# A change to a kernel

A Trainium2 kernel in Tile. Each change is traced through the code before it is run; then its result is given, and at the end why.

## The inputs

From the reference program:

~~~python
D_MODEL = 1024
BATCH = 1
SEQ = 1024
DEPTH = 1
HEAD_DIM = 64
RWKV_HEADS = 8
RWKV_WIDTH = RWKV_HEADS * HEAD_DIM
ATT_HEADS = 8
ATT_WIDTH = ATT_HEADS * HEAD_DIM
IDX_HEADS = 8
IDX_DIM = 64
DECAY_RANK = 64
AAA_RANK = 64
GATE_RANK = 128
MAX_TOPK = 256
Q_BLOCK = 128
ROPE_THETA = 10000.0
D_FF = ((8 * D_MODEL // 3 + 255) // 256) * 256
NORM_EPS = 1e-6
LNX_EPS = 64e-5
RWKV_COLS = 3 * RWKV_WIDTH + DECAY_RANK + AAA_RANK + GATE_RANK
ATT_COLS = 3 * ATT_WIDTH
IDX_COLS = IDX_HEADS * IDX_DIM + IDX_DIM + IDX_HEADS
GATE_COLS = 2 * D_MODEL
IN_COLS = RWKV_COLS + ATT_COLS + IDX_COLS + GATE_COLS
kernel_name = "hybrid_rwkv7_dsa_gated_block"
_drawn_inputs = setup_inputs
def setup_inputs(seed: int = 0) -> dict:
    key = jax.random.key(seed)
    ks = jax.random.split(key, 24)
    nrm = lambda k, shape, s: jax.random.normal(k, shape, jnp.float32) * s
    return {
        "x": jax.random.normal(ks[0], (BATCH, SEQ, D_MODEL), jnp.float32),
        "norm1_g": 1.0 + nrm(ks[1], (D_MODEL,), 0.05),
        "w_in": nrm(ks[2], (D_MODEL, IN_COLS), D_MODEL ** -0.5),
        "tshift_mu": jax.random.uniform(ks[3], (RWKV_COLS,), jnp.float32),
        "w_decay_up": nrm(ks[4], (DECAY_RANK, RWKV_WIDTH), 0.5 * DECAY_RANK ** -0.5),
        "w0": nrm(ks[5], (RWKV_WIDTH,), 0.5),
        "a_up": nrm(ks[6], (AAA_RANK, RWKV_WIDTH), 0.5 * AAA_RANK ** -0.5),
        "a0": nrm(ks[7], (RWKV_WIDTH,), 0.5),
        "g_up": nrm(ks[8], (GATE_RANK, RWKV_WIDTH), GATE_RANK ** -0.5),
        "k_k": 0.85 + nrm(ks[9], (RWKV_WIDTH,), 0.05),
        "k_a": 1.0 + nrm(ks[10], (RWKV_WIDTH,), 0.05),
        "r_k": nrm(ks[11], (RWKV_HEADS, HEAD_DIM), 0.1),
        "lnx_g": 1.0 + nrm(ks[12], (RWKV_WIDTH,), 0.05),
        "lnx_b": nrm(ks[13], (RWKV_WIDTH,), 0.01),
        "w_o_rwkv": nrm(ks[14], (RWKV_WIDTH, D_MODEL), RWKV_WIDTH ** -0.5),
        "w_o_att": nrm(ks[15], (ATT_WIDTH, D_MODEL), ATT_WIDTH ** -0.5),
        "w_out": nrm(ks[16], (D_MODEL, D_MODEL), D_MODEL ** -0.5),
        "norm2_g": 1.0 + nrm(ks[17], (D_MODEL,), 0.05),
        "w_ffn_in": nrm(ks[18], (D_MODEL, 2 * D_FF), D_MODEL ** -0.5),
        "w_ffn_out": nrm(ks[19], (D_FF, D_MODEL), D_FF ** -0.5),
        "normf_g": 1.0 + nrm(ks[20], (D_MODEL,), 0.05),
    }
def setup_inputs(seed=0):
    import zlib
    import numpy as np
    out = dict(_drawn_inputs(seed))
    spreads = {}
    factors = {'w_decay_up': 2.862, 'k_k': 50.771, 'k_a': 2.728, 'lnx_g': 3.531, 'lnx_b': 25.071}
    for name, (base, spread) in spreads.items():
        noise = np.random.default_rng([zlib.crc32(name.encode()), seed]).standard_normal(out[name].shape)
        drawn = base * np.exp(spread * noise) if base else spread * noise
        out[name] = __import__('jax').numpy.asarray(drawn.astype(out[name].dtype))
    for name, factor in factors.items():
        out[name] = (out[name] * factor).astype(out[name].dtype)
    return out
~~~

## The kernel

This version passes the check below. Parts that the changes do not touch are left out, as marked.

~~~python
import math
from collections import deque
from contextlib import ExitStack, nullcontext
import numpy as np
import concourse.bass as bass
import concourse.tile as tile
from concourse import mybir
from concourse._compat import with_exitstack
F32 = mybir.dt.float32
F32R = mybir.dt.float32r
BF16 = mybir.dt.bfloat16
I32 = mybir.dt.int32
I16 = mybir.dt.int16
U16 = mybir.dt.uint16
I8 = mybir.dt.int8
AF = mybir.ActivationFunctionType
ALU = mybir.AluOpType
AX = mybir.AxisListType
D = 1024
S = 1024
# ... lines 21 to 26 stand in the diff
BIG = 1.0e30
CT_R, CT_K, CT_V, CT_WA, CT_GD = 0, 4, 8, 12, 13
CT_Q, CT_AK, CT_AV = 14, 18, 22
CT_IQ, CT_IK = 26, 30
CT_GA, CT_GB = 31, 39
NCT = 47
P_N1, P_N2, P_NF, P_MU, P_W0, P_A0, P_KK, P_KA, P_LG, P_LB, P_RK = 0, 8, 16, 24, 38, 42, 46, 50, 54, 58, 62
NPAR = 66
K_ID, K_ONE, K_CAUS = range(3)
@with_exitstack
def block_kernel(ctx: ExitStack, tc: tile.TileContext, ins: dict, outT: bass.AP, outR: bass.AP, stop=None, dbg=None):
    nc = tc.nc
    V, A, G, T, SY = nc.vector, nc.scalar, nc.gpsimd, nc.tensor, nc.sync
    cp = ctx.enter_context(tc.tile_pool(name="cp", bufs=1))
    wp = ctx.enter_context(tc.tile_pool(name="wp", bufs=2))
    tp = ctx.enter_context(tc.tile_pool(name="tp", bufs=4))
    dp = ctx.enter_context(tc.tile_pool(name="dp", bufs=1, space=bass.MemoryType.DRAM))
    psA = ctx.enter_context(tc.tile_pool(name="psA", bufs=3, space=bass.MemoryType.PSUM))
    psM = ctx.enter_context(tc.tile_pool(name="psM", bufs=5, space=bass.MemoryType.PSUM))
    par = cp.tile([128, NPAR], F32, name="par")
# ... lines 47 to 49 left out
    state = cp.tile([128, 4, 64], F32, tag="S", name="S", bufs=2)
    G.dma_start(kc, ins["consts"][:, 0:2, :])
    ident, ones = kc[:, K_ID, :], kc[:, K_ONE, :]
    A.dma_start(par, ins["params"])
    V.tensor_scalar(omu, par[:, P_MU:P_MU + 14], -1.0, 1.0, op0=ALU.mult, op1=ALU.add)
    hb = cp.tile([128, 16], F32, name="hb")
    V.tensor_scalar(hb[:, 0:8], par[:, P_W0:P_W0 + 8], 0.5, None, op0=ALU.mult)
    V.tensor_scalar(hb[:, 8:12], par[:, P_KA:P_KA + 4], 0.5, None, op0=ALU.mult)
    V.tensor_scalar(hb[:, 12:16], par[:, P_KA:P_KA + 4], -0.5, 1.0, op0=ALU.mult, op1=ALU.add)
    mhalf = cp.tile([128, 16], F32, name="mhalf")
    V.memset(mhalf, -0.5)
    widx = cp.tile([128, 8, 8], F32, name="widx")
    halo = cp.tile([128, 14], F32, name="halo")
    smp = ctx.enter_context(tc.tile_pool(name="smp", bufs=1, side="right"))
    smp.tile([128, 48], F32, name="edge")
    def scratch(name, shape):
        return [dp.tile(shape, F32, name=f"{name}{h}") for h in range(2)]
    d_rw = {ct: dp.tile([n, 128, S], F32, name=f"d_rw{ct}")
            for ct, n in ((CT_R, 4), (CT_K, 4), (CT_V, 4), (CT_WA, 1), (CT_GD, 1))}
    d_q = scratch("d_q", [2, 8, 64, HT])
    d_k = scratch("d_k", [4, 4, 64, HT])
    d_v = scratch("d_v", [4, 128, HT])
    d_iq = scratch("d_iq", [2, 8, 64, HT])
# ... lines 73 to 78 stand in the diff
    d_bs = [dp.tile([2, 4, 256], F32, name=f"d_bs{q}") for q in range(4)]
    d_n = [dp.tile([64, 32, 32], F32, name=f"d_n{q}") for q in range(4)]
    d_w = [dp.tile([64, 32, 32], F32, name=f"d_w{q}") for q in range(4)]
    def acc():
        return psA.tile([128, HT], F32, tag="acc", name="acc")
    def mix():
        return psM.tile([128, HT], F32, tag="mix", name="mix")
    def tmp():
        return tp.tile([128, HT], F32, tag="tmp", name="tmp")
    def split(hi, lo, x):
        A.activation(hi, x, AF.Copy)
        V.tensor_tensor(lo, x, hi.bitcast(F32), op=ALU.subtract)
    wq = [SY]
    def raw_weights(src, nk=8):
        st = wp.tile([128, nk, 128], F32, tag="wst", name="wst", bufs=3)
        wq[0].dma_start(st, src)
        return st
    def weights(src, nk=8, rush=True, st=None, pool=None):
        with tc.high_priority() if rush else nullcontext():
            if st is None:
                st = raw_weights(src, nk)
            hi, lo = ((pool or wp).tile([128, nk, 128], F32R, tag=tag, name=tag, bufs=8 if pool else None)
                      for tag in ("whi", "wlo"))
            split(hi, lo, st)
        return hi, lo
    def mm3(ps, w, act, nk=8, wk=0, ak=0, tok=None):
        whi, wlo = w
        ahi, alo = act
        tok = slice(0, HT) if tok is None else tok
        for k in range(nk):
            T.matmul(ps, whi[:, wk + k, :], ahi[:, ak + k, tok], start=k == 0, stop=False)
            T.matmul(ps, whi[:, wk + k, :], alo[:, ak + k, tok], start=False, stop=False)
            if k % 2:
                yield 4
        for k in range(nk):
            T.matmul(ps, wlo[:, wk + k, :], ahi[:, ak + k, tok], start=False, stop=k == nk - 1)
            if k % 4 == 3 or k == nk - 1:
                yield k % 4 + 1
    def mm3_last(pss, ws, act, nk, tok=slice(0, HT), within=False):
        ahi, alo = act
        def terms(i, ks, js=range(3)):
            ps, (whi, wlo) = pss[i], ws[i]
            for j in js:
                w, a = ((whi, ahi), (wlo, ahi), (whi, alo))[j]
                for k in ks:
                    T.matmul(ps, w[:, k, :], a[:, k, tok], start=k == 0 and j == 0, stop=k == nk - 1 and j == 2)
                yield len(ks)
        n = len(pss) - within
        for i in range(n):
            yield from terms(i, range(nk - 1))
        if within:
            yield from terms(n, range(nk - 1), range(2))
        for i in range(n):
            yield from terms(i, range(nk - 1, nk))
        if within:
            yield from terms(n, range(nk - 1), (2,))
            yield from terms(n, range(nk - 1, nk))
    fill = deque()
    credit = [0]
    def pump(n):
        credit[0] += n
        while credit[0] > 0 and fill:
            try:
                credit[0] -= abs(next(fill[0]))
            except StopIteration:
                fill.popleft()
        if not fill:
            credit[0] = 0
    beside = [None]
    def ticks(n, m):
        for i in range(m):
            pump(n * (i + 1) // m - n * i // m)
            next(beside[0], None)
    def run(*gens):
        for g in gens:
            for _ in g:
                pass
    def run_over(gen):
        for n in gen:
            if n < 0:
                pump(-n)
    def blend(a, b, n, m):
        a, b = iter(a), iter(b)
        while a is not None or b is not None:
            for _ in range(n):
                if a is not None:
                    y = next(a, None)
                    if y is None:
# ... lines 167 to 169 left out
            for _ in range(m):
                if b is not None:
                    y = next(b, None)
                    if y is None:
# ... lines 174 to 176 left out
    def act_tiles(pool, tag, tags=None):
        hi, lo = ((tags or (f"{tag}hi", f"{tag}lo"))[i] for i in range(2))
        return (pool.tile([128, 8, HT], F32R, tag=hi, name=f"{tag}hi"),
                pool.tile([128, 8, HT], F32R, tag=lo, name=f"{tag}lo"))
    def opened(side, name, **kw):
        stack = ExitStack()
        return stack, stack.enter_context(tc.tile_pool(name=name, bufs=1, side=side, reuse_waits="tile", **kw))
    class Rms:
        def __init__(self, h, tok=slice(0, HT)):
            self.h, self.tok, self.n = h, tok, (tok.stop - tok.start) // 128
            self.acc = tp.tile([128, HT], F32, tag="sacc", name="sacc", bufs=2)
        def add(self, k):
            n = 128 * self.n
            if k == 0:
                A.activation(self.acc[:, :n], self.h[:, 0, self.tok], AF.Square)
            else:
                sq = tmp()
                A.activation(sq[:, :n], self.h[:, k, self.tok], AF.Square)
                V.tensor_tensor(self.acc[:, :n], self.acc[:, :n], sq[:, :n], op=ALU.add)
        def columns(self, rs2=None):
            ss, n = mix(), self.n
            for t in range(n):
                T.matmul(ss[:, 2 * t:2 * t + 2], self.acc[:, t * 128:(t + 1) * 128], ones[:, 0:2],
                         start=True, stop=True)
            rs = cp.tile([128, 4], F32, tag="rs", name="rs", bufs=1)
            V.tensor_scalar(rs[:, :n], ss[:, 0:2 * n:2], 1.0 / D, 1e-6, op0=ALU.mult, op1=ALU.add)
            if rs2 is None:
                rs2 = cp.tile([128, 4], F32, tag="rs2", name="rs2", bufs=1)
            G.tensor_tensor(rs2[:, :n], rs[:, :n], mhalf[:, :n], op=ALU.pow)
            self.rs2 = rs2
        def spread(self):
            rb = mix()
# ... lines 209 to 212 left out
        def row(self):
            rb = self.spread()
            row = tp.tile([128, HT], F32, tag="sacc", name="row", bufs=2)
            A.activation(row, rb, AF.Copy)
            return row
    def gsplit(hi, lo, x, gcol):
        g = par[:, gcol:gcol + 1]
        A.activation(hi, x, AF.Copy, scale=g)
        V.scalar_tensor_tensor(lo, x, g, hi.bitcast(F32), op0=ALU.mult, op1=ALU.subtract)
    def load_x(half, h, js):
        src = ins["xT"][:, half * HT:(half + 1) * HT].rearrange("(k p) t -> p k t", p=128)
        for j in js:
            SY.dma_start(h[:, j, :], src[:, j, :])
    rows = [None, None]
    def proj(ct, us, out, off=0):
        w = weights(ins["w_in"][ct])
        for half, u in enumerate(us):
            ps = acc()
            o = off if half == 0 else 0
            yield from mm3(ps[:, :HT - o], w, u, tok=slice(o, HT))
            out(half, ps)
    def stage(pool, dt=F32):
        return pool.tile([128, 2, HT], dt, tag="stg", name="stg", bufs=2)
    def shifted(st, half, ct, x):
        mu = par[:, P_MU + ct:P_MU + ct + 1]
        s, y = st[:, half, :], tmp()
        V.tensor_tensor(y, x, rows[half], op=ALU.mult)
        A.activation(s, y, AF.Copy, scale=omu[:, ct:ct + 1])
# ... lines 241 to 247 left out
    def proj_rwkv(us, pj, groups):
        for g0, n in groups:
            for j in range(n):
                st = stage(pj)
# ... lines 252 to 258 left out
    def rope_a(cs, ps, half, off=0, scale=1.0):
        n, t0 = HT - off, half * HT + off
# ... lines 261 to 264 left out
    def rope_b(cs, ps, ab, pj, dst, half, off=0, scale=1.0):
        n, t0 = HT - off, half * HT + off
        for i, op in ((1, ALU.subtract), (0, ALU.add)):
# ... lines 268 to 270 left out
            st = stage(pj, F32R)
# ... lines 272 to 275 left out
    def proj_rope(ct, us, pj, cs, dst, scale=1.0, off=0, acc=acc):
        wa, wb = weights(ins["w_in"][ct]), weights(ins["w_in"][ct + 1])
        for half, u in enumerate(us):
# ... lines 279 to 294 left out
    def first(us, xp, pj, cp2, cs):
# ... lines 296 to 303 left out
        ws = [tuple(wp.tile([128, 8, 128], F32R, tag=tag, name=tag) for tag in ("whi", "wlo")) for _ in range(2)]
        sqs, raws = [], []
        for half, h in enumerate(hs):
# ... lines 307 to 328 left out
            raw = cp2.tile([128, HT], F32, tag=f"raw{half}", name="raw")
# ... lines 330 to 333 left out
        def scale(half):
# ... lines 335 to 338 left out
        def shift():
            st = stage(pj)
# ... lines 341 to 361 left out
        for half, o in enumerate((off, 0)):
# ... lines 363 to 369 left out
        for half in range(2):
# ... lines 371 to 378 left out
    def proj_v(us, pj):
        def flip(raw, half, j):
# ... lines 381 to 383 left out
            st = stage(pj)
            for t in range(4):
                A.activation(st[:, 0, t * 128:(t + 1) * 128], pt[:, t * 128:(t + 1) * 128], AF.Copy,
                             scale=rsk[:, half, t:t + 1])
# ... lines 388 to 390 left out
        for j in range(4):
            def out(half, ps):
                if len(prev) > 1:
                    flip(*prev.pop(0))
                raw = tmp()
# ... lines 396 to 440 left out
    def rwkv(half, p, consts, ready=None):
        cmask, wup, gup, rmask, ind, ind16 = consts
        def t4(tag, shape=(128, 4, 256)):
            return p.tile(list(shape), F32, tag=tag, name=tag)
        for q in range(2 * half, 2 * half + 2):
# ... lines 446 to 496 left out
            AR = p.tile([128, 4, 4, 2, 64], F32, tag="AR", name="AR")
            sq = AR.rearrange("p c n s t -> p (c n s t)")[:, 0:1024].rearrange("p (c t) -> p c t", c=4)
# ... lines 499 to 552 left out
            for c in range(2):
                s2 = slice(2 * c, 2 * c + 2)
# ... lines 555 to 668 left out
            def finish(pr, yc, y2):
                pt = mix()
                pg = mix()
# ... lines 672 to 691 left out
            for pr in range(2):
                yb = p.tile([128, 2, 512], F32, tag=("P", "x6")[pr], name="yb")
                yc, y2 = yb[:, 0, :], yb[:, 1, :]
                for pa in range(2):
                    c = 2 * pr + pa
                    at = [(pa ^ x, 64 - 64 * (pa ^ x), 64 * (pa ^ x)) for x in range(2)]
                    st = sref[0]
# ... lines 699 to 768 left out
    def masks(bp, p):
        caus = p.tile([128, 128], F32, name="caus")
        bias, kept = {}, {}
        for b in range(8):
            n = (b + 1) * 128
            if b in LATE:
                kept[b] = bp.tile([128, n], F32, name=f"kept{b}")
# ... lines 776 to 818 left out
        V.tensor_scalar(t, si, 31, 0x7fffffff, op0=ALU.arith_shift_right, op1=ALU.bitwise_and)
        V.tensor_tensor(si, si, t, op=ALU.bitwise_xor)
    def select(p, xs, order, nv, bias, junk, junka, scratch):
# ... lines 822 to 853 left out
        V.tensor_tensor(top, z, sgn, op=ALU.mult)
# ... lines 855 to 863 left out
        V.tensor_scalar(z, sgn, 32767.5, None, op0=ALU.mult)
# ... lines 865 to 867 left out
        V.tensor_tensor(low, z, sgn, op=ALU.mult)
        V.tensor_scalar(neg, low, -1.0, None, op0=ALU.mult)
        for i, b in enumerate(order):
# ... lines 871 to 881 left out
            A.activation(bias[b], eq, AF.Copy, scale=BIG, bias=-BIG)
            yield 2
    def attend(half, p, bias):
        blocks, nk = blocks_of[half], (half + 1) * HT
        def load(hp, behind=None):
            eng = G
            k = p.tile([128, 2, 2, nk], F32R, tag="k", name="k", bufs=2)
            if behind is not None:
# ... lines 890 to 895 left out
            v = p.tile([128, nk // 128, 128], F32, tag="v", name="v", bufs=2)
# ... lines 897 to 900 left out
        def load_q(hp, part):
            q = p.tile([128, 2, 256], F32R, tag="q", name="q", bufs=2 + 2 * half)
# ... lines 903 to 905 left out
            kqv[hp][1].append(q)
        def logits(hp, bi, e, kqv, sm):
# ... lines 908 to 910 left out
            L = p.tile([128, nk], F32, tag="L", name="L", bufs=4)
            mx = smp.tile([128, 2], F32, tag="mx", name="mx", bufs=4)
            last = -NEG
            for ci, (c, w) in enumerate(pieces(n)):
                ps = mix()
# ... lines 916 to 921 left out
            A.activation(L[:, :n], L[:, :n], AF.Exp, scale=-1.0, bias=last, accum_out=sm[:, bi, e:e + 1])
            return L
        def turn(bi, L):
            b, pts = blocks[bi], []
            for c in range(0, b + 1, 4):
                w = min(4, b + 1 - c)
                ps = mix()
                for j in range(w):
                    T.transpose(ps[:, j * 128:(j + 1) * 128], L[:, (c + j) * 128:(c + j + 1) * 128], ident)
                pt = p.tile([128, 4, 128], F32, tag="pt", name="pt", bufs=4 + 4 * half)
                A.activation(pt[:, :w, :], ps[:, :w * 128].rearrange("p (j t) -> p j t", j=w), AF.Copy)
                pts.append(pt)
# ... lines 934 to 940 left out
        def close1(sm):
            ri = smp.tile([128, 2, 4], F32, tag="ri", name="ri", bufs=2)
            V.reciprocal(ri.rearrange("p e b -> p b e"), sm)
            return ri
        def close2(ri, py, hp):
            pb, rb = mix(), None
            if half == 0:
# ... lines 948 to 951 left out
                rb = tmp()
                A.activation(rb, pb, AF.Copy)
# ... lines 954 to 956 left out
            rt = tmp()
            A.activation(rt[0:8, 0:128], pb[0:8, 0:128], AF.Copy)
            A.activation(y, py, AF.Copy)
            SY.dma_start(d_s[hp].rearrange("e (b t) -> (e b) t", b=4), rt[0:8, 0:128])
            return None, y
        def close3(x, hp):
            rb = tmp()
            for e in range(2):
                SY.dma_start(rb[64 * e:64 * e + 64, :], d_s[hp][e].partition_broadcast(64))
            return rb, x[1]
        def close4(x, hp):
            rb, y = x
            V.tensor_tensor(rb, y, rb, op=ALU.mult)
            SY.dma_start(d_yb[half][hp], rb)
        def close(closing):
            step, hp, x = closing.pop()
            if step == 2:
                closing.append((3 if half else 4, hp, close2(x, pys[hp], hp)))
            elif step == 3:
                closing.append((4, hp, close3(x, hp)))
            else:
                close4(x, hp)
# ... lines 979 to 981 left out
        for i in range(len(units) + 2):
            if i < len(units):
# ... lines 984 to 992 left out
                if bi == 0:
                    sms[hp] = smp.tile([128, 4, 2], F32, tag="sm", name="sm", bufs=3)
                Ls[i] = []
            for e in range(2):
                if i < len(units):
                    Ls[i].append(logits(hp, bi, e, kqv[hp], sms[hp]))
                    yield 5 if half else (bi + 3) // 2
                if 0 <= i - 1 < len(units):
                    ptss.setdefault(i - 1, []).append(turn(units[i - 1][1], Ls[i - 1][e]))
                    yield 4 if half else (units[i - 1][1] + 3) // 2
            if i >= 2:
                hp2, bi2 = units[i - 2]
                if bi2 == 0:
                    pys[hp2] = mix()
# ... lines 1007 to 1010 left out
                if bi2 == 3:
                    closing.append((2, hp2, ri))
                elif closing:
                    close(closing)
        while closing:
            yield -6
            close(closing)
    def merge(half, zp, zs):
        yt = yhi, ylo = act_tiles(zp, "y", ("s0", "s1"))
        mt = act_tiles(zp, "m", ("s2", "s3"))
        for j in range(8):
            t = ylo[:, j, :].bitcast(F32)
            SY.dma_start(t, (d_ya if j < 4 else d_yb)[half][j % 4])
            split(yhi[:, j, :], ylo[:, j, :], t)
        yield -30
        for d in range(8):
            w = weights(ins["w_o"][d])
            ga, gb = tmp(), tmp()
            SY.dma_start(ga, d_g[half][d])
            SY.dma_start(gb, d_g[half][8 + d])
            pa = acc()
            yield from mm3(pa, w, yt, nk=4)
            V.scalar_tensor_tensor(ga, ga, 1.0, pa, op0=ALU.add, op1=ALU.mult)
            pb = acc()
            yield from mm3(pb, w, yt, nk=4, wk=4, ak=4)
            V.scalar_tensor_tensor(gb, gb, 1.0, pb, op0=ALU.add, op1=ALU.mult)
            V.tensor_tensor(ga, ga, gb, op=ALU.add)
            A.activation(mt[0][:, d, :], ga, AF.Copy, scale=0.5)
            V.scalar_tensor_tensor(mt[1][:, d, :], ga, 0.5, mt[0][:, d, :].bitcast(F32), op0=ALU.mult,
                                   op1=ALU.subtract)
        yield -10
# ... lines 1042 to 1048 stand in the diff
            yield from mm3_last(pss, [weights(ins["w_out"][d]) for d in range(2)], mt, 8)
        for d in range(8):
            if d < len(pss):
                ps = pss[d]
            else:
# ... lines 1054 to 1062 stand in the diff
        zs.extend((zt, sq))
    def mm3_late(pss, ws, act):
        ahi, alo = act
        for ks in (range(7), range(7, 8)):
            for ps, (whi, wlo) in zip(pss, ws):
                for w in (whi, wlo):
                    for k in ks:
                        T.matmul(ps, w[:, k, :], ahi[:, k, :], start=k == 0 and w is whi, stop=False)
                    yield len(ks)
        for ps, (whi, _) in zip(pss, ws):
            for k in range(8):
                T.matmul(ps, whi[:, k, :], alo[:, k, :], start=False, stop=k == 7)
            yield 8
    def ffn_in(f, zs, gi):
        z, sq = zs[:2]
        g0, gn = GROUPS[gi]
# ... lines 1079 to 1085 stand in the diff
                    yield n
                    if i == 3:
                        sq.columns()
                zs.append(sq.row())
                yield 4
# ... lines 1091 to 1103 stand in the diff
        final = sqs is not None
        if final:
            h = zp.tile([128, 8, HT], F32, tag="s1", name="h")
            sqs.append(Rms(h))
            for d in range(8):
                G.dma_start(h[:, d, :], d_h[half][d])
        def w(d):
            return weights(ins["w_fo1"][d] if final else ins["w_fo0"][gi, d], gn)
        pss = [acc() for _ in range(1 if final else 2)]
        yield from mm3_last(pss, [w(d) for d in range(len(pss))], f, gn, within=half == 1)
        for d in range(8):
            if final:
                t = h[:, d, :]
            else:
                t = tmp()
                SY.dma_start(t, d_h[half][d])
            if d < len(pss):
                ps = pss[d]
            else:
                ps = acc()
                yield from mm3(ps, w(d), f, nk=gn)
            V.tensor_tensor(t, t, ps, op=ALU.add)
            if final:
                sqs[0].add(d)
            else:
                SY.dma_start(d_h[half][d], t)
    def norm_out(half, sq, shared=(), stores=None):
        yield -18
        for k in shared:
            u = sq.h[:, k, sq.tok]
            A.activation(u, u, AF.Copy, scale=par[:, P_NF + k:P_NF + k + 1])
        sq.columns()
        yield -22
        rb = sq.spread()
        if shared:
            row = tmp()[:, :128 * sq.n]
            A.activation(row, rb, AF.Copy)
        for k in [*shared, *(k for k in range(8) if k not in shared)]:
            u = sq.h[:, k, sq.tok]
            if k in shared:
                G.tensor_tensor(u, u, row, op=ALU.mult)
            else:
                V.scalar_tensor_tensor(u, u, par[:, P_NF + k:P_NF + k + 1], rb, op0=ALU.mult, op1=ALU.mult)
            dst = outT[k * 128:(k + 1) * 128, half * HT + sq.tok.start:half * HT + sq.tok.stop]
            if k in shared:
                stores.append((dst, u))
            else:
                SY.dma_start(dst, u)
    def finish_out(half, zp, f):
        gn, n = GROUPS[-1][1], HT - 128
        tok, last = slice(0, n), slice(n, HT)
        h = zp.tile([128, 8, HT], F32, tag="s1", name="h")
        for d in range(8):
            G.dma_start(h[:, d, :], d_h[half][d])
        with tc.tile_pool(name="wf", bufs=1, side="left", reuse_waits="tile") as wf:
            whi, wlo = (wf.tile([128, 8, gn, 128], F32R, name=f"wf{i}") for i in range(2))
# ... lines 1160 to 1162 left out
            G.dma_start(grow, ins["normf"].partition_broadcast(128))
            def w(d):
                with tc.high_priority():
                    split(whi[:, d], wlo[:, d], raw_weights(ins["w_fo1"][d], gn))
                return whi[:, d], wlo[:, d]
            sq = Rms(h, tok)
            pss = [acc()[:, :n] for _ in range(3)]
            run(mm3_last(pss, [w(d) for d in range(3)], f, gn, tok))
            for d in range(8):
                if d < 3:
                    ps = pss[d]
                else:
                    ps = acc()[:, :n]
                    run(mm3(ps, w(d), f, nk=gn, tok=tok))
                V.tensor_tensor(h[:, d, tok], h[:, d, tok], ps, op=ALU.add)
                sq.add(d)
                if d in (4, 5):
                    c, m = (0, 4) if d == 4 else (4, 2)
                    pt = mix()
                    for i in range(m):
                        T.transpose(pt[:, i * 128:(i + 1) * 128], h[:, c + i, last], ident)
                    A.activation(hT[:, c * 128:(c + m) * 128], pt[:, :m * 128], AF.Copy)
            stores = []
            before = norm_out(half, sq, (5, 6, 7), stores)
            next(before)
            for g, (c, m) in enumerate(((0, 4), (4, 2), (6, 2))):
                cols = slice(c * 128, (c + m) * 128)
                ps = acc()[:, :m * 128]
                for k in range(gn):
                    for a, b in ((f[0], whi), (f[1], whi), (f[0], wlo)):
                        T.matmul(ps, a[:, k, last], b[:, c:c + m, k, :], start=k == 0 and a is f[0] and b is whi,
                                 stop=k == gn - 1 and b is wlo)
# ... lines 1195 to 1197 left out
                    if (g, k) in ((0, 2), (1, 3)):
                        next(before, None)
                x, sum_ = tmp()[:, :m * 128], ss[:, g:g + 1]
                if g < 2:
                    with tc.high_priority():
                        V.tensor_tensor(hT[:, cols], hT[:, cols], ps, op=ALU.add)
                    A.activation(x, hT[:, cols], AF.Square, accum_out=sum_)
                    with tc.high_priority():
                        V.tensor_scalar(sum_, sum_, 1.0 / D, ss[:, g - 1:g] if g else 1e-6, op0=ALU.mult, op1=ALU.add)
                        V.tensor_tensor(hT[:, cols], hT[:, cols], grow[:, cols], op=ALU.mult)
            squared = A.activation(x, ps, AF.Square, accum_out=sum_)
            with tc.issue_after(squared.ins):
                for d, u in stores:
                    A.dma_start(d, u)
            V.tensor_scalar(sum_, sum_, 1.0 / D, ss[:, 1:2], op0=ALU.mult, op1=ALU.add)
            rs = ss[:, 3:4]
            G.tensor_tensor(rs, sum_, mhalf[:, 0:1], op=ALU.pow)
            A.activation(out[:, 0:512], hT[:, 0:512], AF.Copy, scale=rs)
            A.dma_start(outR[:, 0:512], out[:, 0:512])
# ... lines 1217 to 1229 stand in the diff
    ctx.enter_context(tc.manual_schedule(engines={mybir.EngineType.PE}))
    su, us = [], []
    for half in (1, 0):
        st, up = opened("left", f"up{half}")
        su.append(st)
        us.insert(0, act_tiles(up, f"u{half}"))
    sb, bp = opened("right", "bp")
    sc_, cp2 = opened("right", "cs")
    caus, bias, kept = masks(bp, cp2)
    cs = cp2.tile([128, 2, S], F32, name="cs")
    sx = [opened("right", f"xp{half}") for half in range(2)]
    spj, pj = opened("left", "pj")
    run(proj_iq(us, pj, cs, proj_rwkv(us, pj, [(CT_GD, 1)]), *first(us, [p for _, p in sx], pj, cp2, cs)))
    for st, _ in reversed(sx):
        st.close()
    ss, sp = opened("right", "se")
    ss1, sp1 = opened("right", "se1")
    fill.append(chain(proj_rwkv(us, pj, [(CT_K, 4), (CT_R, 4), (CT_V, 4)]), proj_qk(us, pj, cs)))
    pump(64)
    scs = scores(sp, sp1, caus, kept)
    ss1.close()
    junkl = bp.tile([128, S], I8, name="junkl")
    with tc.tile_pool(name="se2", bufs=1, side="right", reuse_waits="tile") as sp2:
        order = [5, 2, 4, 3]
        for b in order + LATE:
            image(scs[b], sp2.tile([128, (b + 1) * 128], I32, tag="im", name="im", bufs=2))
            pump(10)
        junk = [sp2.tile([128, S], BF16, tag=f"junk{i}", name="junk") for i in range(2)]
        for y in select(sp2, [scs[b] for b in order], order, 2, bias, *junk,
                        lambda n: sp2.tile([128, S], BF16, tag="mk", name="mk", bufs=4)[:, :n]):
            pump((17, 18, 22)[y])
    run(*fill)
    fill.clear()
    fill.append(proj_v(us, pj))
    beside[0] = select(bp, [kept[b] for b in LATE], LATE, 0, bias, None, junkl,
                  lambda n: tmp().bitcast(BF16)[:, :n])
    fill.append(proj_gates(0, us[0], range(16)))
    ss.close()
    sc_.close()
    wq[0] = A
    sr, rp = opened("right", "rw")
    consts = rwkv_consts(rp)
    at0 = []
    def att0():
        spj.close()
        su.pop().close()
        at0.append(opened("right", "at0"))
        gates = proj_gates(1, us[1], range(16))
        for _ in range(16):
            yield next(gates)
# ... lines 1280 to 1286 stand in the diff
        at0[0][0].close()
        su.pop().close()
# ... lines 1289 to 1295 stand in the diff
    sr.close()
    with tc.tile_pool(name="at1", bufs=1, side="right", reuse_waits="tile") as ap:
# ... lines 1298 to 1316 stand in the diff
    p, f = i[:, None], i[None, :]
    k = np.zeros((128, 3, 128), np.float32)
    k[:, K_ID] = p == f
    k[:, K_ONE] = 1.0
    k[:, K_CAUS] = np.where(f <= p, 0.0, NEG)
    return k
def _rope():
    inv = (np.float32(1.0) / np.power(np.float32(10000.0), np.arange(32, dtype=np.float32) * np.float32(2.0)
                                      / np.float32(64.0))).astype(np.float32)
    ang = (np.arange(S, dtype=np.float32)[:, None] * inv[None, :]).astype(np.float32).astype(np.float64)
    r = np.zeros((128, 2, S), np.float32)
    r[:, 0] = np.tile(np.cos(ang).T, (4, 1))
    r[:, 1] = np.tile(np.sin(ang).T, (4, 1))
    return r
def _layout(x, norm1_g, w_in, tshift_mu, w_decay_up, w0, a_up, a0, g_up, k_k, k_a, r_k,
            lnx_g, lnx_b, w_o_rwkv, w_o_att, w_out, norm2_g, w_ffn_in, w_ffn_out, normf_g):
# ... lines 1333 to 1362 left out
    wi = cols(w_ffn_in)
    a["w_ffn_in"] = np.ascontiguousarray(np.stack([wi[:NFF], wi[NFF:]], axis=1).reshape(2 * NFF, 128, 8, 128))
# ... lines 1365 to 1368 left out
def kernel(**inputs):
    import concourse.bacc as bacc
    from concourse.bass_utils import run_bass_kernel_spmd
    arrays = _layout(**{k: np.asarray(v) for k, v in inputs.items()})
    nc = bacc.Bacc("TRN2", target_bir_lowering=False, num_devices=1)
    ins = {k: nc.dram_tensor(f"in_{k}", v.shape, mybir.dt.from_np(v.dtype), kind="ExternalInput").ap()
# ... lines 1375 to 1377 left out
    with tile.TileContext(nc) as tc:
        block_kernel(tc, ins, *outs)
# ... lines 1380 to 1382 left out
~~~

## The check

Each version is built for the chip and then run in the instruction-level simulator with its race detector on. The run must end, and the outputs must be finite and agree with the reference within bounds. A version can fail by a data race, a semaphore race, a deadlock, NaN or inf, wrong values, a read of memory that it has not written, or a refusal by the build. The simulator fills memory that was never written with NaN and refuses most reads of bytes that still belong to an earlier tile. Tile gives a tile its slot at its first write; tiles of one tag take their slots in the order in which the code first writes them, while other ready work may be reordered; a deadlock over slots is found when the kernel is built.

## Change 1, to the kernel above

~~~diff
--- before.py
+++ after.py
@@ -21,6 +21,7 @@
 HT = 512
 NFF = 22
 GROUPS = [(0, 8), (8, 8), (16, 6)]
+JOINT = 2
 TOPK = 256
 C1 = math.exp(-0.5)
 NEG = -3.0e38
@@ -73,6 +74,8 @@
     d_ik = scratch("d_ik", [2, 64, HT])
     d_g = scratch("d_g", [16, 128, HT])
     d_h = scratch("d_h", [8, 128, HT])
+    d_f = scratch("d_f", [GROUPS[JOINT][1], 128, HT])
+    d_z = dp.tile([8, 128, HT], F32, name="d_z")
     d_ya = scratch("d_ya", [4, 128, HT])
     d_yb = scratch("d_yb", [4, 128, HT])
     d_s = dp.tile([4, 2, HT], F32, name="d_s")
@@ -1042,7 +1045,7 @@
         h = zp.tile([128, 8, HT], F32, tag="s0", name="h")
         load_x(half, h, range(8))
         sq = Rms(h)
-        zt = zhi, zlo = act_tiles(zp, "z", ("s1", "s3"))
+        zt = zhi, zlo = act_tiles(zp, "z", ("s1", "s3")) if half == 0 else (None, None)
         pss = []
         if half == 0:
             pss = [acc(), acc()]
@@ -1054,9 +1057,13 @@
                 ps = acc()
                 yield from mm3(ps, weights(ins["w_out"][d]), mt)
             V.tensor_tensor(h[:, d, :], h[:, d, :], ps, op=ALU.add)
-            A.activation(zhi[:, d, :], h[:, d, :], AF.Copy, scale=par[:, P_N2 + d:P_N2 + d + 1])
+            if half == 0:
+                A.activation(zhi[:, d, :], h[:, d, :], AF.Copy, scale=par[:, P_N2 + d:P_N2 + d + 1])
             SY.dma_start(d_h[half][d], h[:, d, :])
             sq.add(d)
+        if half == 1:
+            zs.extend((h, sq))
+            return
         for d in range(8):
             V.scalar_tensor_tensor(zlo[:, d, :], h[:, d, :], par[:, P_N2 + d:P_N2 + d + 1],
                                    zhi[:, d, :].bitcast(F32), op0=ALU.mult, op1=ALU.subtract)
@@ -1079,7 +1086,7 @@
         for j in range(gn):
             pg, pu = acc(), acc()
             src = [ins["w_ffn_in"][2 * (g0 + j) + i] for i in range(2)]
-            if gi == j == 0:
+            if gi == j == 0 and sq is not None:
                 ws = [weights(x) for x in src]
                 first_ = mm3_late([pg, pu], ws, z)
                 for i, n in enumerate(first_):
@@ -1091,13 +1098,18 @@
             else:
                 yield from mm3(pg, weights(src[0]), z)
                 yield from mm3(pu, weights(src[1]), z)
-            row = zs[2]
-            x, t = tmp(), tmp()
-            V.tensor_tensor(x, pg, row, op=ALU.mult)
-            A.activation(t, x, AF.Tanh, scale=0.5)
-            V.scalar_tensor_tensor(t, t, 1.0, x, op0=ALU.add, op1=ALU.mult)
-            V.scalar_tensor_tensor(x, pu, 0.5, row, op0=ALU.mult, op1=ALU.mult)
-            V.tensor_tensor(t, t, x, op=ALU.mult)
+            t = tmp()
+            if sq is None:
+                A.activation(t, pg, AF.Tanh, scale=0.5)
+                V.scalar_tensor_tensor(t, t, 1.0, pg, op0=ALU.add, op1=ALU.mult)
+                V.scalar_tensor_tensor(t, pu, 0.5, t, op0=ALU.mult, op1=ALU.mult)
+            else:
+                row, x = zs[2], tmp()
+                V.tensor_tensor(x, pg, row, op=ALU.mult)
+                A.activation(t, x, AF.Tanh, scale=0.5)
+                V.scalar_tensor_tensor(t, t, 1.0, x, op0=ALU.add, op1=ALU.mult)
+                V.scalar_tensor_tensor(x, pu, 0.5, row, op0=ALU.mult, op1=ALU.mult)
+                V.tensor_tensor(t, t, x, op=ALU.mult)
             split(f[0][:, j, :], f[1][:, j, :], t)
     def ffn_out(half, zp, f, gi, sqs=None):
         gn = GROUPS[gi][1]
@@ -1217,13 +1229,175 @@
             V.scalar_tensor_tensor(out[:, cols], ps, rs, grow[:, cols], op0=ALU.mult, op1=ALU.mult)
             V.tensor_scalar(out[:, 512:768], hT[:, 512:768], rs, None, op0=ALU.mult)
             SY.dma_start(outR[:, 512:1024], out[:, 512:1024])
-    def ffn(half, zp, zs, kept):
-        for gi in range(len(GROUPS)):
-            f = act_tiles(zp, "f", ("s2", "s0"))
+    def ffn(half, zp, zs, tags, after=None):
+        for gi in range(JOINT):
+            f = act_tiles(zp, "f", tags)
             yield from ffn_in(f, zs, gi)
-            if gi < len(GROUPS) - 1:
-                yield from ffn_out(half, zp, f, gi)
-        kept.append(f)
+            side = iter(after() if after and gi == JOINT - 1 else ())
+            for i, n in enumerate(ffn_out(half, zp, f, gi)):
+                yield n
+                if i % 3 == 2:
+                    next(side, None)
+            for _ in side:
+                pass
+    def scaled(z, row):
+        zhi, zlo = z
+        for k in range(8):
+            hi, lo, t = zhi[:, k, :], zlo[:, k, :], tmp()
+            V.tensor_tensor(t, hi.bitcast(F32), lo.bitcast(F32), op=ALU.add)
+            V.tensor_tensor(t, t, row, op=ALU.mult)
+            split(hi, lo, t)
+            SY.dma_start(d_z[k], t)
+            yield
+    class Planes:
+        def __init__(self, *aps):
+            self.aps = aps
+        def __getitem__(self, at):
+            return self.aps[at[1]][:, at[2]]
+    def parts(t):
+        return [t[:, k, :] for k in range(4)], [t[:, 4 + k, :] for k in range(4)]
+    def joint(z0, zp0, zs1, zp1, md):
+        g0, gn = GROUPS[JOINT]
+        h, sq = zs1
+        def raw(j, i):
+            return raw_weights(ins["w_ffn_in"][2 * (g0 + j) + i])
+        def ring(x):
+            t = md.tile([128, 2, 4, 128], F32R, tag="sw", name="sw", bufs=6)
+            split(t[:, 0], t[:, 1], x)
+            return t[:, 0], t[:, 1]
+        def first_rows(j):
+            w[j] = {"g": raw(j, 0)}
+            hi, lo = weights(None, st=w[j]["g"], rush=False)
+            w[j]["a11"], w[j]["a12"] = (hi[:, 0:4], lo[:, 0:4]), (hi[:, 4:8], lo[:, 4:8])
+        def s1(j):
+            u = w[j]["u"] = raw(j, 1)
+            s = w[j]["s"] = md.tile([128, 4, 128], F32, tag="sr", name="sr")
+            V.tensor_tensor(s, u[:, 0:4], u[:, 4:8], op=ALU.add)
+            w[j]["s1"] = ring(s)
+        def s2(j):
+            s = w[j]["s"]
+            V.tensor_tensor(s, s, w[j]["g"][:, 0:4], op=ALU.subtract)
+            w[j]["s2"] = ring(s)
+        def s4(j):
+            s = w[j]["s"]
+            V.tensor_tensor(s, w[j]["g"][:, 4:8], s, op=ALU.subtract)
+            w[j]["s4"] = ring(s)
+        def s3(j):
+            s = w[j]["s"]
+            V.tensor_tensor(s, w[j]["g"][:, 0:4], w[j]["u"][:, 0:4], op=ALU.subtract)
+            w[j]["s3"] = ring(s)
+            w[j]["a22"] = ring(w[j]["u"][:, 4:8])
+        def product(ps, weight, act, opens):
+            (whi, wlo), (hi, lo) = weight, act
+            for k in range(4):
+                T.matmul(ps, whi[:, k, :], hi[k], start=opens and k == 0, stop=False, skip_group_check=True)
+                T.matmul(ps, whi[:, k, :], lo[k], start=False, stop=False, skip_group_check=True)
+            for k in range(4):
+                T.matmul(ps, wlo[:, k, :], hi[k], start=False, stop=k == 3, skip_group_check=True)
+        def m1(j):
+            X[j] = mix()
+            product(X[j], w[j]["a11"], b11, True)
+            c[j] = tmp()
+            A.activation(c[j], X[j], AF.Copy)
+        def m2(j):
+            p = mix()
+            product(p, w[j]["a12"], b21, True)
+            V.tensor_tensor(c[j], c[j], p, op=ALU.add)
+            t = f0[j] = md.tile([128, HT], F32, tag="t0", name="t0", bufs=2)
+            A.activation(t, c[j], AF.Tanh, scale=0.5)
+            V.scalar_tensor_tensor(t, t, 1.0, c[j], op0=ALU.add, op1=ALU.mult)
+        w, X, c, f0 = {}, {}, {}, {}
+        first_rows(0)
+        s1(0)
+        s2(0)
+        s4(0)
+        s3(0)
+        first_rows(1)
+        sq.columns()
+        pump(10)
+        row = sq.row()
+        pump(16)
+        b11, b21 = ([[x[:, k, :] for k in ks] for x in z0] for ks in (range(4), range(4, 8)))
+        def normed(k):
+            V.scalar_tensor_tensor(h[:, k, :], h[:, k, :], par[:, P_N2 + k:P_N2 + k + 1], row,
+                                   op0=ALU.mult, op1=ALU.mult)
+        def pair(pool, tag):
+            t = pool.tile([128, 8, HT], F32R, tag=tag, name=tag)
+            return t, parts(t)
+        def old(k):
+            t = tmp()
+            SY.dma_start(t, d_z[k])
+            return t
+        t1, T1 = pair(zp1, "s2")
+        for k in range(4):
+            normed(k)
+            x = old(k)
+            V.tensor_tensor(x, h[:, k, :], x, op=ALU.subtract)
+            split(t1[:, k, :], t1[:, 4 + k, :], x)
+        pump(30)
+        m1(0)
+        m2(0)
+        (t2, T2), (t3, T3) = pair(zp1, "s3"), pair(zp0, "s2")
+        for k in range(4):
+            normed(4 + k)
+            x, y = tmp(), old(k)
+            V.tensor_tensor(x, h[:, 4 + k, :], h[:, k, :], op=ALU.subtract)
+            V.tensor_tensor(y, y, x, op=ALU.add)
+            split(t2[:, k, :], t2[:, 4 + k, :], y)
+            split(t3[:, k, :], t3[:, 4 + k, :], x)
+        run(*fill)
+        fill.clear()
+        b22, B22 = pair(zp1, "s1")
+        for k in range(4):
+            split(b22[:, k, :], b22[:, 4 + k, :], h[:, 4 + k, :])
+        t4, T4 = pair(zp0, "s0")
+        for k in range(4):
+            x = old(4 + k)
+            V.tensor_tensor(x, x, t2[:, k, :].bitcast(F32), op=ALU.subtract)
+            V.tensor_tensor(x, x, t2[:, 4 + k, :].bitcast(F32), op=ALU.subtract)
+            split(t4[:, k, :], t4[:, 4 + k, :], x)
+        for j in range(gn):
+            nxt = j + 1 < gn
+            Y = acc()
+            product(Y, w[j]["s1"], T1, True)
+            m5 = md.tile([128, HT], F32, tag="m5", name="m5")
+            A.activation(m5, Y, AF.Copy)
+            if nxt:
+                s1(j + 1)
+                m1(j + 1)
+            product(X[j], w[j]["s2"], T2, False)
+            u2 = md.tile([128, HT], F32, tag="u2", name="u2")
+            A.activation(u2, X[j], AF.Copy)
+            if nxt:
+                s2(j + 1)
+            product(Y, w[j]["s4"], B22, False)
+            V.tensor_tensor(u2, u2, Y, op=ALU.add)
+            t = tmp()
+            A.activation(t, u2, AF.Tanh, scale=0.5)
+            if nxt:
+                s4(j + 1)
+            V.scalar_tensor_tensor(t, t, 1.0, u2, op0=ALU.add, op1=ALU.mult)
+            product(X[j], w[j]["s3"], T3, False)
+            V.tensor_tensor(m5, X[j], m5, op=ALU.add)
+            if nxt:
+                s3(j + 1)
+                m2(j + 1)
+                if j + 2 < gn:
+                    first_rows(j + 2)
+            V.scalar_tensor_tensor(t, m5, 0.5, t, op0=ALU.mult, op1=ALU.mult)
+            SY.dma_start(d_f[1][j], t)
+            product(X[j], w[j]["a22"], T4, False)
+            V.scalar_tensor_tensor(f0[j], X[j], 0.5, f0[j], op0=ALU.mult, op1=ALU.mult)
+            SY.dma_start(d_f[0][j], f0[j])
+        t, B12 = pair(zp1, "s2")
+        for k in range(4):
+            split(t[:, k, :], t[:, 4 + k, :], h[:, k, :])
+        return [Planes(*(a + b)) for a, b in zip(B12, B22)]
+    def reload(half, f):
+        for j in range(GROUPS[JOINT][1]):
+            t = f[1][:, j, :].bitcast(F32)
+            SY.dma_start(t, d_f[half][j])
+            split(f[0][:, j, :], f[1][:, j, :], t)
     def chain(*gens):
         for g in gens:
             yield from g
@@ -1280,7 +1454,7 @@
         yield from blend(attend(0, at0[0][1], bias), gates, 2, 2)
     fill.append(att0())
     rwkv(0, rp, consts)
-    zps, z0, f0 = [], [], []
+    zps, z0 = [], []
     def ready():
         run(*fill)
         fill.clear()
@@ -1289,7 +1463,7 @@
         zps.append(opened("left", "zp0"))
         m = merge(0, zps[0][1], z0)
         next(m)
-        fill.append(chain(m, ffn(0, zps[0][1], z0, f0)))
+        fill.append(chain(m, ffn(0, zps[0][1], z0, ("s2", "s0"), lambda: scaled(z0[0], z0[2]))))
     rwkv(1, rp, consts, ready)
     wq[0] = SY
     sz0, zp0 = zps[0]
@@ -1298,19 +1472,27 @@
         pump(130)
         for n in attend(1, ap, bias):
             pump(abs(n))
-        run(*fill)
-        fill.clear()
     sb.close()
-    (sz1, zp1), z1, f1, sq0 = opened("right", "zp1"), [], [], []
-    fill.append(ffn_out(0, zp0, f0[0], 2, sq0))
-    run_over(merge(1, zp1, z1))
+    (sz1, zp1), zs1, sq0 = opened("right", "zp1"), [], []
+    run_over(merge(1, zp1, zs1))
+    smd, md = opened("right", "md")
+    z1 = joint(z0[0], zp0, zs1, zp1, md)
+    smd.close()
+    fj = act_tiles(zp0, "f", ("s2", "s0"))
+    reload(0, fj)
+    fill.append(ffn(1, zp1, [z1, None], ("s3", "s0")))
+    pump(48)
+    run_over(ffn_out(0, zp0, fj, JOINT, sq0))
+    pump(60)
+    run_over(norm_out(0, sq0[0]))
+    pump(300)
+    sz0.close()
+    sfj, fp = opened("right", "fj")
+    fj = tuple(fp.tile([128, GROUPS[JOINT][1], HT], F32R, name=f"fj{i}") for i in range(2))
+    reload(1, fj)
     run(*fill)
-    fill.append(ffn(1, zp1, z1, f1))
-    pump(100)
-    run_over(norm_out(0, sq0[0]))
-    run(*fill)
-    sz0.close()
-    finish_out(1, zp1, f1[0])
+    finish_out(1, zp1, fj)
+    sfj.close()
     sz1.close()
 def _consts():
     i = np.arange(128)
~~~

### Trace

1. Hunks in order.
 - `JOINT = 2`: the last feed-forward group (`(16, 6)`) is handled for both halves together. New DRAM tiles are `d_f` and `d_z`.
 - `merge`: half 1 makes no `zt` and returns `(h, sq)`, with `h` in tag `s0`.
 - `ffn_in`: a branch for `sq is None`, without `row`.
 - `ffn`: two groups only, with `scaled` run beside the last `ffn_out`.
 - `joint`: seven products per tile. It uses tags `sw`, `sr`, `t0`, `m5`, `u2`, PSUM `mix` and `acc`, and zp0/zp1 tags `s0..s3`.
 - Tail: `run(*fill)` after `attend(1)` is removed, and `reload`, `md` and `fj` are added.

2. Does the algebra hold? Name A11, A12 the halves of gate, A21, A22 the halves of up, and B11, B21 / B12, B22 the halves of z0 / z1. The code forms S1 = A21+A22, S2 = S1−A11, S4 = A12−S2, S3 = A11−A21. `t1` = B12−B11. `t3` = B22−B12. `t2` = B11+t3 = B22−t1. `t4` = B21−t2. X goes M1, then +S2T2 = U2, then +S3T3 = U3, then +A22T4 = up of half 0. Y is S1T1, then +S4B22, and u2+Y is gate of half 1. m5+U3 is up of half 1. c = M1+M2 is gate of half 0. Each is the right block.

3. Scaling. `scaled` multiplies hi+lo by `z0[2]`, and `normed` multiplies `h` by gain and row, so both sides carry the norm. The new `ffn_in` branch gives 0.5·pu·(tanh(pg/2)+1)·pg, correct without a row. Every Vector instruction there has one PSUM input.

4. PSUM. X[j] is opened by `start=opens and k == 0` once; later products use `start=False` into the same whole bank. The Trainium skill says bits stay set until the next first matmul on that bank, and that a synchronised mid-group read is allowed. So X and Y keep adding after the copies. Live `mix` tiles: X[j], X[j+1] and p, three of five. Y is one of three `acc`.

5. The `sw` ring, six slots. For j=0, s1, s2, s4, s3 and a22 take five; s1(1) takes the sixth. s2(1) needs s1(0), whose product is already issued. s4(1) follows the s2(0) product, s3(1) the s4(0) product, and a22(1) the s3(0) product. At that point the live ones are a22(0) and five of j=1: six. The middle trips repeat, and at j=5 `nxt` is false. `t0` has two slots for f0[j] and f0[j+1]. `wst` holds g1, u1, g2 at most: three. These rings turn without a cycle.

6. Space during `joint`, in bytes per partition. zp0 65536, zp1 65536. md: 24576+2048+4096+2048+2048 = 34816. wp: 12288+16384 = 28672. tp: 8192+4096 = 12288. Sum 206848. The visible cp and smp tiles, with 32-byte padding, are about 4.4 KB: `state` 2048, `kc` 1024, `par` 288, the rest small. That gives about 211300 against about 212800 (about 208 KiB). It fits by about 1.5 KB; lines 47–49 hide some names, though their uses suggest small tiles.

7. Tags in zp. `t1` goes to zp1 `s2`, `t2` to `s3`, `b22` to `s1`, while `h` stays in `s0`. `mt` (s2, s3) and y lo (s1) are dead by then. z0 keeps zp0 `s1` and `s3`; t3 and t4 take `s2` and `s0`, f's tags. B12 reuses `s2` after the last T1 product. `ffn(1)` uses `s3` and `s0`, both finished. `finish_out` takes `s1` after `run(*fill)`. No live tile is overwritten.

8. `Planes.__getitem__` takes `(slice, k, tok)` and returns `aps[k][:, tok]`; `zip(B12, B22)` joins hi lists, then lo lists, eight each. `mm3` indexes it that way. Pools close last-in first-out: smd, then sfj, then sz1 on the right; sz0 on the left.

9. Who writes `d_z` and rescales z0 before `old(k)` and `m1(0)`? The filler, in `ffn_out(0, gi=1)`. Its yields number 12 (48 units) plus 36 (144 units), with `side` advanced at i = 2, 5, …; the eighth step falls at i=23, when 96 of 192 units are left. If more than about 170 units remain on entry to `joint` (the fourth step, at i=11, leaves 144), an `old` read precedes its write.

10. The same leftover against `whi`/`wlo`, two slots each. `first_rows(0)` and `first_rows(1)` take both before `pump(10)`, `pump(16)`, `pump(30)`. If the filler calls `weights` in those pumps, its split waits for hi0's release. hi0 is last read by `m1(0)`/`m2(0)`, later on PE, which is kept in code order. That would be a slot deadlock at build. It needs a new output tile (24 units each) to begin, that is, more than roughly one tile left.

11. How much is left? Filler after `next(m)`: merge 394, group 0 about 388+192, group 1 384+192, near 1550, which is 288 less than before. Supply: the pumps of `rwkv(1)` (hidden), `pump(130)`, `attend(1)` with 16·18 = 288, 18 from its three closing yields, plus hidden yields, and 40 in `merge(1)`. The lines deciding the remainder are left out. An empty queue makes all three pumps harmless.

12. The tail pause. `pump(48)` stops near the end of j=0 with pg and pu held. `ffn_out(0, final)` opens one `acc` at a time, so the third slot serves it, and its one weight pair at a time leaves room. `sacc`: z0's row is released after `scaled`; acc and row of half 1 follow in order. No cycle appears.

13. Weighing. Algebra, rings, space and lifetimes close. The riskiest new access is z0/`d_z` together with the two `whi` slots under leftover filler (steps 9–10); `JOINT = 2` in the loop `for gi in range(JOINT)` shortens the queue by 288 units, which favours an empty queue but does not prove it. A pass is the forecast, with a build-time deadlock as the main alternative.

Verdict before the run: it passes the check (chance of passing: 62 in 100).

### Result

The version deadlocked.

~~~text
DeadlockException: Deadlock detected!
Tile h_13417 (needed by I-13419, InstDMACopy from kernel.py::1121) is waiting for a slot of tag 's1' of pool 'zp0' (bufs=1); all of that tag's slots are held by zhi_7433.
Tile whi_12345 (needed by I-12347, InstActivation from kernel.py::92) is waiting for a slot of tag 'whi' (without tag= or offset=, a tile's tag is its name) of pool 'wp' (bufs=2); all of that tag's slots are held by whi_12293, whi_12321.
Tile wst_12445 (needed by I-12446, InstDMACopy from kernel.py::97) is waiting for a slot of tag 'wst' (without tag= or offset=, a tile's tag is its name) of pool 'wp' (bufs=3); all of that tag's slots are held by wst_12319, wst_12343, wst_12410.
Tile tmp_12400 (needed by I-12401, InstDMACopy from kernel.py::1329) is waiting for a slot of tag 'tmp' (without tag= or offset=, a tile's tag is its name) of pool 'tp' (bufs=4); all of that tag's slots are held by tmp_12340, tmp_12382, tmp_12388, tmp_12394.
If the tiles on a line above must be live at the same time, raise bufs= for their tag or give some of them another tag.
  line 1560, in kernel: with tile.TileContext(nc) as tc:
~~~

## Trying a fix

Step 10: first_rows(0) and first_rows(1) hold whi_12293 and whi_12321, so the filler's whi_12345 waits, blocking PE before row's spread; old's tmp_12400 stalls behind it. Keeping one pair free until the filler drains suffices; draining before t3 also frees its s2 slot.

~~~diff
--- before.py
+++ after.py
@@ -1313,5 +1313,4 @@
         s4(0)
         s3(0)
-        first_rows(1)
         sq.columns()
         pump(10)
@@ -1338,4 +1337,7 @@
         m1(0)
         m2(0)
+        run(*fill)
+        fill.clear()
+        first_rows(1)
         (t2, T2), (t3, T3) = pair(zp1, "s3"), pair(zp0, "s2")
         for k in range(4):
@@ -1346,6 +1348,4 @@
             split(t2[:, k, :], t2[:, 4 + k, :], y)
             split(t3[:, k, :], t3[:, 4 + k, :], x)
-        run(*fill)
-        fill.clear()
         b22, B22 = pair(zp1, "s1")
         for k in range(4):
~~~

Only row 0's pair is held during the pumps, so filler weights rotate through the other slot and PE reaches the spread. The second row is written after the filler, before m1(1). The t3 splits no longer hold tmp slots while waiting for later filler work to release s2. No tile or space is added. The narrow space total and faults in the joint loop or the tail that the deadlock hid remain the risks. Chance of passing: 66 in 100.

The patched version passed the check.

The run confirms that the cycle is gone and no second fault shows; the patched version was not run on a chip. The patch cures the fault for the check and keeps the joint products. It puts the last filler ahead of preparing `t2` and `t3` in the code, and takes row 1's weights later. The `s2` hunk was not tested alone. That the filler stood ahead of `spread` rests partly on left-out lines.

## Why change 1 failed

The rule comes from the code and the message: a slot holder's last reader must not follow, on an in-order engine, work that waits for that slot. `tc.manual_schedule(engines={mybir.EngineType.PE})` supplies the order. Before the change, `run(*fill)` after `attend(1, ap, bias)` emptied the queue, and in the printed tail no `weights` pair was held across a pump that could emit other weights.

On a chip. The build stops while the instructions are being ordered, so no program exists and nothing reaches a chip.

The trace in hindsight. Step 10 described the real cycle: "hi0 is last read by `m1(0)`/`m2(0)`, later on PE". Step 11's "An empty queue makes all three pumps harmless" is true, but nothing printed shows that the queue is empty there. Step 13 went wrong by resting its forecast of a pass on "favours an empty queue". The 288 units saved were set against a supply never totalled.

The printed code spoke the other way: the change removes `run(*fill)` after `attend(1, ap, bias)`, puts three pumps into `joint`, and places a new `run(*fill)` after `m2(0)`. Those lines provide for a queue that still holds work.

Step 5's count of "g1, u1, g2" in `wst` and its "These rings turn without a cycle" hold only for the loop over `j`, after the drain: in the pumps before it, filler weights share `wst`, `whi` and `wlo`. The recounts of 96, 288 and 1550 units hold.

Step 9's order of `d_z` writes was not what the build reported. In the patched version the first `old(k)` reads and `m1(0)` still precede the drain, with `if i % 3 == 2:` unchanged, and the run met no fault there.

To carry over. When a change takes the last slots of a shared tag and then pumps queued work before the in-order reader that frees them, check whether that work needs the same tag. A drain placed after the reader shows that the queue may not be empty.
